# A change to a kernel

A Trainium2 kernel in raw Bass. Each change is traced through the code before it is run; then its result is given, and at the end why.

## The inputs

From the reference program:

~~~python
D_MODEL = 1024
BATCH = 1
SEQ = 256
DEPTH = 2
EPS = 1e-6
N_MEM = 256
MLSTM_HEADS = 4
MLSTM_DH = 128
MLSTM_W = MLSTM_HEADS * MLSTM_DH
MLSTM_CHUNK = 128
CONV_W = 4
M_INIT = -1e30
DIL_PATTERNS = ((128, 1), (512, 4), (2048, 16))
DIL_HEADS_PER_GROUP = 4
DIL_DH = 64
DIL_W = 3 * DIL_HEADS_PER_GROUP * DIL_DH
DIL_OUT_W = DIL_HEADS_PER_GROUP * DIL_DH
Q_BLOCK = 128
MEM_HEADS = 4
MEM_DH = 128
MEM_W = MEM_HEADS * MEM_DH
N_BRANCH = 3
IN_SPLITS = (MLSTM_W, MLSTM_W, MLSTM_W, MLSTM_W, 2 * MLSTM_HEADS, DIL_W, DIL_W, DIL_W, MEM_W, N_BRANCH * D_MODEL)
IN_COLS = 4 * MLSTM_W + 2 * MLSTM_HEADS + 3 * DIL_W + MEM_W + N_BRANCH * D_MODEL
D_FF = 11 * D_MODEL // 4
N_EXPERTS = 8
TOP_K = 2
D_FF_EXPERT = 7 * D_MODEL // 2
MOE_TOKEN_BLOCK = 128
N_DENSE = (DEPTH + 1) // 2
N_MOE = DEPTH // 2
kernel_name = 'hybrid_mlstm_dilated_memory_moe'
_drawn_inputs = setup_inputs
def setup_inputs(seed: int = 0) -> dict:
    key = jax.random.key(seed)
    ks = jax.random.split(key, 24)
    def nrm(k, shape, scale):
        return jax.random.normal(k, shape, jnp.float32) * scale
    def gain(k, shape):
        return 1.0 + 0.02 * jax.random.normal(k, shape, jnp.float32)
    b_i = nrm(ks[4], (DEPTH, MLSTM_HEADS), 0.1)
    b_f = 3.0 + nrm(ks[5], (DEPTH, MLSTM_HEADS), 0.5)
    return {
        'x': nrm(ks[0], (BATCH, SEQ, D_MODEL), 1.0),
        'mem': nrm(ks[1], (BATCH, N_MEM, D_MODEL), 1.0),
        'norm_mix': gain(ks[2], (DEPTH, D_MODEL)),
        'w_in': nrm(ks[3], (DEPTH, D_MODEL, IN_COLS), D_MODEL ** -0.5),
        'conv_qk': nrm(ks[6], (DEPTH, CONV_W, 2 * MLSTM_W), CONV_W ** -0.5),
        'b_gate_if': jnp.concatenate([b_i, b_f], axis=-1),
        'mlstm_norm': gain(ks[7], (DEPTH, MLSTM_W)),
        'norm_mem': gain(ks[8], (DEPTH, D_MODEL)),
        'w_mem_kv': nrm(ks[9], (DEPTH, D_MODEL, 2 * MEM_W), D_MODEL ** -0.5),
        'w_br_m': nrm(ks[10], (DEPTH, MLSTM_W, D_MODEL), MLSTM_W ** -0.5),
        'w_br_d': nrm(ks[11], (DEPTH, DIL_OUT_W, D_MODEL), DIL_OUT_W ** -0.5),
        'w_br_x': nrm(ks[12], (DEPTH, MEM_W, D_MODEL), MEM_W ** -0.5),
        'w_out': nrm(ks[13], (DEPTH, D_MODEL, D_MODEL), D_MODEL ** -0.5),
        'norm_ffn': gain(ks[14], (DEPTH, D_MODEL)),
        'ffn_w_gate': nrm(ks[15], (N_DENSE, D_MODEL, D_FF), D_MODEL ** -0.5),
        'ffn_w_up': nrm(ks[16], (N_DENSE, D_MODEL, D_FF), D_MODEL ** -0.5),
        'ffn_w_down': nrm(ks[17], (N_DENSE, D_FF, D_MODEL), D_FF ** -0.5),
        'moe_router': nrm(ks[18], (N_MOE, D_MODEL, N_EXPERTS), D_MODEL ** -0.5),
        'moe_w_gate': nrm(ks[19], (N_MOE, N_EXPERTS, D_MODEL, D_FF_EXPERT), D_MODEL ** -0.5),
        'moe_w_up': nrm(ks[20], (N_MOE, N_EXPERTS, D_MODEL, D_FF_EXPERT), D_MODEL ** -0.5),
        'moe_w_down': nrm(ks[21], (N_MOE, N_EXPERTS, D_FF_EXPERT, D_MODEL), D_FF_EXPERT ** -0.5),
        'norm_final': gain(ks[22], (D_MODEL,)),
    }
def setup_inputs(seed=0):
    import zlib
    import numpy as np
    out = dict(_drawn_inputs(seed))
    spreads = {}
    factors = {'mlstm_norm': 14.449, 'norm_mem': 8.0, 'norm_final': 7.981, 'norm_ffn': 4.315}
    for name, (base, spread) in spreads.items():
        noise = np.random.default_rng([zlib.crc32(name.encode()), seed]).standard_normal(out[name].shape)
        drawn = base * np.exp(spread * noise) if base else spread * noise
        out[name] = __import__('jax').numpy.asarray(drawn.astype(out[name].dtype))
    for name, factor in factors.items():
        out[name] = (out[name] * factor).astype(out[name].dtype)
    return out
~~~

## The kernel

This version passes the check below. Parts that the changes do not touch are left out, as marked.

~~~python
import concourse.bass as bass
from concourse import mybir
from contextlib import ExitStack
def hybrid_trunk(nc: bass.Bass, x_in, mem_in, norm_mix, w_in, conv_qk, b_gate_if, mlstm_norm, norm_mem,
                 w_mem_kv, w_br_m, w_br_d, w_br_x, w_out, norm_ffn, ffn_w_gate, ffn_w_up, ffn_w_down,
                 moe_router, moe_w_gate, moe_w_up, moe_w_down, norm_final, out):
    f32, f32r, i32 = mybir.dt.float32, mybir.dt.float32r, mybir.dt.int32
    ALU, ACT, AX = mybir.AluOpType, mybir.ActivationFunctionType, mybir.AxisListType
    P = 128
    S, D = x_in.shape[1], x_in.shape[2]
    L = w_in.shape[0]
    TT, KT = S // P, D // P
    NM = mem_in.shape[1]
    MH, MD = 4, 128
    MW = MH * MD
    XH, XD = 4, 128
    XW = XH * XD
    DG, DHG, DD = 3, 4, 64
    DW = DG * DHG * DD
    E = moe_router.shape[2]
# ... lines 21 to 33 left out
    MRAW, MHI = 7, 7
    AHEAD, MAHEAD = 3, 3
    HC = 512
# ... lines 37 to 45 left out
    def mixer_plan(l):
        mem = w_mem_kv[l]
        units = [(i * UC, "F", ("km", i)) for i in range(XW // UC)] + [(XW + i * UC, "T", ("vm", i)) for i in range(XW // UC)]
        for i, (c0, form, to) in enumerate(units):
# ... lines 50 to 56 left out
        def add(kind, c0, width, form):
# ... lines 58 to 86 left out
        for s, (c0, n, form, to) in enumerate(units):
            plan.append(("unit", dict(c=chunk(w, 0, KT, c0, n), form=form, to=to, l=l, ex=extras.pop(s, []), src="x")))
        assert not extras
        for pos, (b, wb, kt) in enumerate(((1, w_br_d[l], DHG * DD // P), (0, w_br_m[l], MW // P), (2, w_br_x[l], XW // P))):
# ... lines 91 to 119 left out
    NDC = len(chunks)
# ... lines 121 to 130 left out
    with ctx:
        base = (nc.sbuf_base + 31) // 32 * 32
        top = [base]
        def at(name, shape, dt=f32, off=None):
            size = 4
            for n in shape[1:]:
                size *= n
            if off is None:
                off = top[0]
                top[0] += (size + 31) // 32 * 32
            return nc.alloc_sbuf_tensor_at(name, shape, dt, offset=off)
# ... lines 142 to 144 left out
        o_xthi = top[0]
# ... lines 146 to 149 left out
        xn = at("x_normed", [P, TT, D])
        gain = at("gain", [P, D])
        o_xn, o_gain = o_x + TT * D * 4, o_x + 2 * TT * D * 4
        g0 = top[0]
        gates = at("gates", [P, 3, TT, D])
# ... lines 155 to 159 left out
        wml = at("mlstm_w", [P, MH, 3 * P], off=g0 + 16448)
        mthi = at("memT_hi", [P, KT, NM], f32r, off=g0)
# ... lines 162 to 167 stand in the diff
        hmT = [at("hmT_hi", [P, 4, S], f32r, off=r1), at("hmT_lo", [P, 4, S], f32r, off=r1 + 4 * S * 4)]
        r2 = top[0]
# ... lines 170 to 181 left out
        top[0] = max(top[0], r1 + 52 * 1024)
# ... lines 183 to 193 left out
        junk = at("junk", [P, TT, D], off=f0)
        sg = at("silu_g", [P, 2, HC], off=f0)
        hh = at("hidden", [P, 2, HC], off=f0 + 4096)
        hThi = at("hiddenT_hi", [P, 2, 4 * P], f32r, off=f0 + 8192)
        hTlo = at("hiddenT_lo", [P, 2, 4 * P], f32r, off=f0 + 12288)
        xehi = at("xe_hi", [P, KT, P], f32r, off=r1)
        xelo = at("xe_lo", [P, KT, P], f32r, off=r1 + 4096)
        yhi = at("y_hi", [P, D], f32r, off=r1 + 8192)
        ylo = at("y_lo", [P, D], f32r, off=r1 + 12288)
# ... lines 203 to 209 stand in the diff
        ident = at("ident", [P, P])
        identr = at("ident_r", [P, P], f32r)
        ones = at("ones", [P, P])
# ... lines 213 to 218 left out
        NCW, NROWS = L * 4 * 8, L * 4 * 8 + 3 * L * KT
        cwn = at("channel_rows", [NROWS, P], off=r1 + 2048)
# ... lines 221 to 251 left out
        ni8 = at("half_bits8", [P, TT * MH], i32)
        v8 = at("var8", [P, TT * MH])
# ... lines 254 to 261 stand in the diff
        eg = at("exp_logits", [P, TT, E])
        dg = at("gate_den", [P, TT])
        posm = at("position", [P, TT, E])
        tmx = at("most_tokens", [P, 1])
        tab = at("route_table", [P, E + 1, TT])
        gtab = at("gate_table", [P, E + 1, TT, 2], f32r)
        geg = at("gates_e", [P, TT, E])
# ... lines 269 to 274 left out
        assert top[0] <= nc.sbuf_usable_end, (top[0], nc.sbuf_usable_end)
        ps = nc.alloc_psum_tensor("ps", [P, 8, HC], f32)
        def sem(name):
            return ctx.enter_context(nc.semaphore(name))
        raw_loaded = [sem(f"raw_loaded{i}") for i in range(RAW)]
        moe_loaded = [sem(f"moe_loaded{i}") for i in range(MRAW)]
        hi_done, lo_done, chunk_used = sem("hi_done"), sem("lo_done"), sem("chunk_used")
        ident_made, bif_loaded = sem("ident_made"), sem("gate_bias_loaded")
        consts_loaded, consts_made, masks_made = sem("consts_loaded"), sem("consts_made"), sem("masks_made")
# ... lines 284 to 289 stand in the diff
        unit_done, unit_act, unit_dve = sem("unit_done"), sem("unit_read_act"), sem("unit_read_dve")
        conv_acc, conv_tanh, conv_done = sem("conv_acc"), sem("conv_tanh"), sem("conv_done")
        gate_done = sem("gates_done")
        if_neg, if_ln, logf = sem("neg_abs_ready"), sem("softplus_ready"), sem("log_f_ready")
        cum_psum, diag_ready, rows_psum, rows_read = sem("cum_psum"), sem("diag_ready"), sem("rows_psum"), sem("rows_read")
        em_in, em_ready, wml_ready = sem("m_row_ready"), sem("exp_neg_m_ready"), sem("mlstm_w_ready")
        s_mem, s_ml, s_d = sem("mem_scores"), sem("mlstm_scores"), sem("dil_scores")
        max_mem, max_d, d_masked = sem("mem_max"), sem("dil_max"), sem("dil_masked")
        p_mem, p_d, sw_ml = sem("mem_probs"), sem("dil_probs"), sem("mlstm_weighted")
        pt_psum, pt_ready = sem("probsT_psum"), sem("probsT_ready")
        mix_psum, mix_read = sem("mix_psum"), sem("mix_read")
        hm_ready = sem("h_m_ready")
# ... lines 302 to 311 stand in the diff
        m_yhi, m_gs = sem("moe_y_hi"), sem("moe_slot_gate")
        out_stored = sem("out_stored")
        gunits = []
        for kind, a in plan:
# ... lines 316 to 327 left out
        for kind, a in plan:
# ... lines 329 to 343 left out
        for kind, a in plan:
# ... lines 345 to 358 left out
        for kind, a in plan:
# ... lines 360 to 367 left out
        def narrow(c):
            kt, n_ = chunks[c][1:]
# ... lines 370 to 384 left out
        def evac(l, kind, i=None):
# ... lines 386 to 397 left out
        def _(eng):
# ... lines 399 to 412 left out
            def experts(r):
                with eng.Fori(0, E) as e:
                    for k, (kind, j, part) in enumerate(moe_chunks):
                        eng.wait_ge(chunk_used, e * EC + (NDC + r * E * EC + k - MRAW + 1))
                        w = {"g": moe_w_gate, "u": moe_w_up, "d": moe_w_down}[kind][0][bass.ds(e, 1)]
                        if kind == "d":
                            k0 = 4 * j + 2 * part
                            src = w[:, k0 * P:(k0 + 2) * P, 0:D]
                            dst = view(raw_moe[k % MRAW], D, 2)
                        else:
                            src = w[:, 4 * part * P:4 * (part + 1) * P, j * HC:(j + 1) * HC]
                            dst = view(raw_moe[k % MRAW], HC, 4)
# ... lines 425 to 437 left out
        def _(eng):
            n = [0]
            def link(ins):
                n[0] += 1
                ins.then_inc(pool_seq, 1)
                eng.wait_ge(pool_seq, n[0])
# ... lines 444 to 474 left out
            for l in range(1, L):
# ... lines 476 to 478 left out
                eng.dma_start(mln[:, :], mlstm_norm[l].partition_broadcast(P)).then_inc(mln_loaded, 16)
            eng.wait_ge(tr_psum, tr_ht[L - 1][4] + 1)
            eng.dma_start(gain[:, :], norm_ffn[L - 1].partition_broadcast(P)).then_inc(gain_loaded, 16)
            eng.wait_ge(merged_ready, 4 * L)
# ... lines 483 to 493 stand in the diff
            def link(ins):
                n[0] += 1
                ins.then_inc(act_seq, 1)
                eng.wait_ge(act_seq, n[0])
            def act(dst, src, func=ACT.Copy, **kw):
                return eng.activation(dst, src, func, **kw)
            def split_hi(c):
                if c >= NDC:
                    split_hi_moe(0, 0, c - NDC)
                    return
                kt, n_ = chunks[c][1:]
                eng.wait_ge(raw_loaded[c % RAW], 16 * (c // RAW + 1))
                if c >= HI:
                    eng.wait_ge(chunk_used, c - HI + 1)
                if n_ <= 2 * MH:
                    act(narrow(c)[:, :, 0, :], view(raw[c % RAW], n_, kt)).then_inc(hi_done, 1)
                    return
                act(hi[c % HI][:, 0:kt * n_], raw[c % RAW][:, 0:kt * n_]).then_inc(hi_done, 1)
            def split_hi_moe(r, e, m):
                eng.wait_ge(moe_loaded[m % MRAW], e * (16 * EC // MRAW) + 16 * (m // MRAW + 1 + r * E * EC // MRAW))
                eng.wait_ge(chunk_used, e * EC + (NDC + r * E * EC + m - MHI + 1))
# ... lines 515 to 521 left out
            def xt(a):
                dst = mthi if a["src"] == "mem" else xthi
# ... lines 524 to 530 left out
            def unit(a):
# ... lines 532 to 536 left out
                if kind in ("km", "qx", "qd", "kd"):
                    dst = {"km": kmT, "qx": qx, "qd": qd, "kd": kd}[kind]
                    act(dst[:, 2 * i:2 * i + 2, :], fm2).then_inc(unit_act, 1)
# ... lines 540 to 558 left out
                    link(act(ef[:, :, :], nab[:, :, :], ACT.Exp))
                    act(ef[:, :, :], ef[:, :, :], ACT.Ln, bias=1.0).then_inc(if_ln, 1)
# ... lines 561 to 569 stand in the diff
                pt = slots_mem * l + k + (XH if name[0] == "d" else 0)
                mix = mixes * l + k + {"m": 0, "d": XH + MH}.get(name[0], 0)
# ... lines 572 to 604 left out
                    act(probsT[:, :, :], ps[:, 5:8, 0:3 * P]).then_inc(pt_ready, 1)
                elif name == "ht":
# ... lines 607 to 618 stand in the diff
                elif kind == "unit":
                    unit(a)
                elif kind == "outproj" and a["q"] == 1:
                    for t in range(TT):
                        eng.wait_ge(unit_dve, read_count(a["u"] + t))
                        mean_square(xn, t, a["h"]).then_inc(squares, 1)
                elif kind == "gate":
                    p = a["p"]
                    eng.wait_ge(chunk_used, a["c"] + 1)
                    if p >= 2:
                        eng.wait_ge(hid_done, p - 1)
                    act(sg[:, p % 2, :], ps[:, (2 * p) % 4, :], ACT.Silu).then_inc(silu_done, 1)
                elif kind == "up":
                    p = a["p"]
                    eng.wait_ge(hid_done, p + 1)
                    if p >= 2:
                        eng.wait_ge(chunk_used, chunk_of["down", p - 2] + 1)
                    act(hThi[:, p % 2, :], hh[:, p % 2, :]).then_inc(hid_hi, 1)
            def hidden_hi(r, e, j):
                eng.wait_ge(m_tp, e * NJ + (r * E * NJ + j + 1))
                act(hThi[:, j % 2, :], ps[:, 4 + j % 2, :]).then_inc(m_thi, 1)
            def gathered_hi(r, e):
                eng.wait_ge(m_gath, e + (r * E + 1))
                act(xehi[:, :, :].rearrange("p k s -> p (k s)"), ps[:, 2:4, :].rearrange("p a b -> p (a b)"))\
                    .then_inc(m_xehi, 1)
            def experts(r):
# ... lines 645 to 647 left out
                with eng.Fori(0, E) as e:
                    act(warm[:, :], ident[:, 0:1], ACT.Silu)
                    for k, (kind, j, part) in enumerate(moe_chunks):
# ... lines 651 to 657 left out
                        if kind == "u" and part == 1 and j == 1:
                            eng.wait_ge(m_putp, e + (r * E + 1))
                            act(put[:, :, :].rearrange("p t s -> p (t s)"), ps[:, 5, 0:TT * P]).then_inc(m_put, 1)
# ... lines 661 to 670 left out
                    eng.wait_ge(chunk_used, e * EC + (NDC + (r * E + 1) * EC))
# ... lines 672 to 674 left out
                for i in range(4):
                    eng.wait_ge(m_added, (r + 1) * (E + 1) * 4 - 3 + i)
                    mean_square(junk, i % 2, i // 2).then_inc(m_squares, 1)
            eng.wait_ge(flag_ready, 1)
            over = eng.value_load(flag[0:1, 0:1], min_val=0, max_val=1)
            experts(0)
            with eng.If(over > 0):
                experts(1)
        @block.tensor
        def _(eng):
            def mm3(dst, a, b, first, last):
                eng.matmul(dst, a[0], b[0], start=first, stop=False)
                eng.matmul(dst, a[0], b[1], start=False, stop=False)
                return eng.matmul(dst, a[1], b[0], start=False, stop=last)
            def mm(dst, pairs):
                for i, (a, b) in enumerate(pairs):
                    last = eng.matmul(dst, a, b, start=i == 0, stop=i == len(pairs) - 1)
                return last
            def parts(pair, *index):
                return tuple(t[index] for t in pair)
            XT = (xthi, xtlo)
            def weights(c):
                kt, n_ = chunks[c][1:]
                return view(hi[c % HI], n_, kt), view(lo[c % RAW], n_, kt)
            def transposes(bank, src, ks):
                for i, k in enumerate(ks):
                    for t in range(TT):
                        last = eng.transpose(ps[:, bank, (i * TT + t) * P:(i * TT + t + 1) * P],
                                             src[:, t, k * P:(k + 1) * P], ident[:, :])
                last.then_inc(tr_psum, 1)
            def xt_part(a, first, k):
                if first and k % 2 == 0 and a.get("fresh") is not None:
                    eng.wait_ge(tr_lo, a["fresh"] + k // 2 + 1)
            def unit(a):
                c, u, l = a["c"], a["u"], a["l"]
                kt, n_ = chunks[c][1:]
# ... lines 711 to 713 left out
                if a["form"] == "F":
                    for f in range(n_ // P):
                        for k in range(kt):
                            xt_part(a, f == 0, k)
                            last = mm3(ps[:, u % 2, f * S:(f + 1) * S], parts(w, slice(None), k, slice(f * P, (f + 1) * P)),
                                       parts(xT, slice(None), k), k == 0, k == kt - 1)
                elif n_ <= 2 * MH:
                    w2 = narrow(c)
                    for t in range(TT):
                        o = t * 2 * n_
                        for k in range(kt):
                            xt_part(a, t == 0, k)
                            xk = parts(xT, slice(None), k, slice(t * P, (t + 1) * P))
                            both = w2[:, k, :, :].rearrange("p b n -> p (b n)")
                            if k == 0:
                                eng.matmul(ps[:, u % 2, o:o + 2 * n_], xk[0], both, start=True, stop=False)
                            last = eng.matmul(ps[:, u % 2, o:o + n_], xk[1], w2[:, k, 0, :], start=False, stop=False)
                            if k:
                                last = eng.matmul(ps[:, u % 2, o:o + 2 * n_], xk[0], both, start=False, stop=k == kt - 1)
                else:
                    for t in range(TT):
                        for k in range(kt):
                            xt_part(a, t == 0, k)
                            last = mm3(ps[:, u % 2, t * n_:(t + 1) * n_], parts(xT, slice(None), k, slice(t * P, (t + 1) * P)),
                                       parts(w, slice(None), k), k == 0, k == kt - 1)
                last.then_inc(chunk_used, 1)
                for name, k in a["ex"]:
                    extra(name, k, l, a)
            def extra(name, k, l, a):
                pt = slots_mem * l + k + (XH if name[0] == "d" else 0)
                mix = mixes * l + k + {"m": XH if name[:2] == "ml" else 0, "d": XH + MH}.get(name[0], 0)
                if name == "memA":
                    eng.wait_ge(unit_act, evac(l, "qx"))
                    if k >= 2:
# ... lines 748 to 751 left out
                elif name == "memC":
                    eng.wait_ge(p_mem, XH * l + k + 1)
                    if pt:
                        eng.wait_ge(pt_ready, pt)
                    pv = probs[:, k % 2, 0:2, :].rearrange("p a b -> p (a b)")
                    for i in range(4):
                        last = eng.transpose(ps[:, 5, i * P:(i + 1) * P], pv[:, i * P:(i + 1) * P], ident[:, :])
                    last.then_inc(pt_psum, 1)
                elif name == "memE":
                    eng.wait_ge(pt_ready, pt + 1)
                    if mix:
                        eng.wait_ge(mix_read, mix)
# ... lines 764 to 769 left out
                elif name == "cum":
                    eng.wait_ge(logf, l + 1)
                    mm(ps[:, 7, 0:MH], [(upper[:, :], lf[:, 0, :])])
                    mm(ps[:, 7, MH:2 * MH], [(ones[:, :], lf[:, 0, :]), (upper[:, :], lf[:, 1, :])]).then_inc(cum_psum, 1)
                elif name in ("brow", "mrow"):
                    n_ = 2 * l + (name == "mrow")
                    eng.wait_ge(diag_ready, n_ + 1)
                    eng.wait_ge(pt_ready, slots_mem * l + XH)
                    if n_:
                        eng.wait_ge(rows_read, n_)
# ... lines 780 to 809 left out
                elif name == "dT":
                    eng.wait_ge(p_d, DHG * l + k + 1)
                    eng.wait_ge(pt_ready, pt)
                    if not k:
                        eng.wait_ge(rows_read, 2 * l + 2)
                    for b in range(3):
                        for g in range(DG):
                            last = eng.transpose(ps[:, 5 + b, g * P:(g + 1) * P],
                                                 probs[:, k % 2, g, b * P:(b + 1) * P], ident[:, :])
                    last.then_inc(pt_psum, 1)
                elif name == "dE":
                    eng.wait_ge(pt_ready, pt + 1)
                    eng.wait_ge(mix_read, mix)
# ... lines 823 to 827 left out
                elif name == "ht":
# ... lines 829 to 837 left out
                    if HT_ORDER.index(k) >= 2:
                        eng.wait_ge(tr_lo, a["tr"][k] - 1)
                    transposes(ht_bank(k), src, ks)
            def keep_warm(n_, bank=3):
                for _ in range(n_):
                    eng.matmul(ps[:, bank, 0:P], ones[:, :], ones[:, :], start=True, stop=True)
            def normed_transposes(a):
                src, rd = (mem, rdm) if a["src"] == "mem" else (x, rdx)
                if a["n"] % 3 == 2:
                    keep_warm(16)
# ... lines 848 to 856 left out
                if a["n"] == 4:
                    eng.wait_ge(y_read, 4)
                for q in range(KT // 2):
                    for i in range(2):
                        for t in range(TT):
                            last = eng.matmul(ps[:, 4 + q, (i * TT + t) * P:(i * TT + t + 1) * P],
                                              src[:, t, (2 * q + i) * P:(2 * q + i + 1) * P], rd[:, t, :],
                                              start=True, stop=True)
                    last.then_inc(tr_psum, 1)
            eng.wait_ge(ident_made, 1)
            keep_warm(8)
            eng.wait_ge(consts_loaded, 64)
            eng.transpose(ps[:, 3, 0:NROWS], cwn[:, :], ident[0:NROWS, 0:NROWS]).then_inc(cw_psum, 1)
            for kind, a in plan:
                l = a.get("l")
                if kind == "xt":
                    normed_transposes(a)
                elif kind == "merged":
# ... lines 875 to 920 left out
                elif kind == "down":
                    p = a["p"]
                    eng.wait_ge(hid_lo, p + 1)
# ... lines 924 to 933 left out
            eng.wait_ge(route_sel, 1)
            mm(ps[:, 7, 0:E], [(upper_s[:, :], sel[:, 0, :])])
            mm(ps[:, 7, E:2 * E], [(ones[:, :], sel[:, 0, :]), (upper_s[:, :], sel[:, 1, :])])
            mm(ps[:, 7, 2 * E:3 * E], [(ones[:, :], sel[:, 0, :]), (ones[:, :], sel[:, 1, :])]).then_inc(route_pos, 1)
            def gather(r, e, first=False):
                if first:
                    keep_warm(12)
                eng.wait_ge(m_pick, e + (r * E + 1))
                if first:
# ... lines 943 to 949 stand in the diff
                for i in range(4):
                    h, t = i // 2, i % 2
                    if t == 0:
                        eng.wait_ge(m_y, e * 2 + (r * (E + 1) * 2 + h + 1))
                    if i >= 2:
                        eng.wait_ge(m_added, e * 4 + (r * (E + 1) * 4 + i - 1))
                    mm(ps[:, 4 + i % 2, :], [(put[:, t, :], v[:, h * HC:(h + 1) * HC]) for v in (yhi, ylo)])\
                        .then_inc(m_scat, 1)
            def hidden_T(r, e, j):
                eng.wait_ge(m_hid, e * NJ + (r * E * NJ + j + 1))
                for i in range(4):
                    last = eng.transpose(ps[:, 4 + j % 2, i * P:(i + 1) * P], hh[:, j % 2, i * P:(i + 1) * P], ident[:, :])
                last.then_inc(m_tp, 1)
            def experts_all(r):
                gather(r, 0, first=True)
                keep_warm(10, bank=1)
                with eng.Fori(0, E) as e:
                    eng.wait_ge(m_xelo, e + (r * E + 1))
                    for k in range(EC):
                        expert_chunk(r, e, k)
                        if k == EC - 4:
                            eng.wait_ge(m_tlo, e * NJ + (r * E * NJ + NJ - 2))
# ... lines 972 to 976 left out
            def expert_chunk(r, e, k):
                kind, j, part = moe_chunks[k]
                eng.wait_ge(lo_done, e * EC + (NDC + r * E * EC + k + 1))
                if kind == "d":
                    w = view(hi_moe[k % MHI], D, 2), view(lo_moe[k % MRAW], D, 2)
                    if part == 0:
                        eng.wait_ge(m_tlo, e * NJ + (r * E * NJ + j + 1))
# ... lines 984 to 1023 left out
        def _(eng):
            n = [0]
            def link(ins):
                n[0] += 1
                ins.then_inc(dve_seq, 1)
                eng.wait_ge(dve_seq, n[0])
            tt, ts, stt = eng.tensor_tensor, eng.tensor_scalar, eng.scalar_tensor_tensor
            def split_lo(c):
# ... lines 1032 to 1034 left out
                kt, n_ = chunks[c][1:]
# ... lines 1036 to 1063 left out
            def stats(n_):
                src, rd = (mem, rdm) if n_ == 0 else (x, rdx)
                if n_ % 3 != 2:
                    for t in range(TT):
                        if n_ < 2:
                            eng.wait_ge((x_loaded if n_ else mem_loaded)[t], 16)
# ... lines 1070 to 1072 left out
                else:
                    eng.wait_ge(squares, 4 * (n_ // 3 + 1))
# ... lines 1075 to 1077 left out
                for t in range(TT):
                    last = ts(rd[:, t, :], ident[:, :], rstd[:, t:t + 1], None, ALU.mult)
                last.then_inc(rstd_ready, 1)
            def xt(a):
                hi_, lo_ = (mthi, mtlo) if a["src"] == "mem" else (xthi, xtlo)
                for q in range(KT // 2):
                    eng.wait_ge(tr_hi, a["tr"] + q + 1)
                    for i in range(2):
                        k = 2 * q + i
# ... lines 1087 to 1094 stand in the diff
                            .then_inc(normed, 1)
            def conv(l, ci, u):
# ... lines 1097 to 1139 left out
            def extra(name, k, l, a):
# ... lines 1141 to 1147 left out
                elif name in ("memE", "dE"):
                    eng.wait_ge(mix_psum, mix + 1)
                    link(eng.reciprocal(rec[:, :], den[:, k % 2, :]))
                    dst, w_ = (hx, XD) if name == "memE" else (hd, DD)
# ... lines 1152 to 1164 left out
                elif name == "brow":
                    eng.wait_ge(rows_psum, 2 * l + 1)
                    heads = [ps[:, 5 + t, :].rearrange("p (h j) -> p h j", h=MH) for t in range(TT)]
                    cm = dmask[:, 0:1, 0:P].broadcast_to([P, MH, P])
# ... lines 1169 to 1177 left out
                elif name == "mrow":
                    eng.wait_ge(rows_psum, 2 * l + 2)
                    heads = [ps[:, 5 + t, :].rearrange("p (h j) -> p h j", h=MH) for t in range(TT)]
                    cm = maskT[:, :].unsqueeze(1).broadcast_to([P, MH, P])
# ... lines 1182 to 1203 left out
                elif name == "mlF":
# ... lines 1205 to 1214 left out
                    tt(hm[:, :, :], hm[:, :, :], so[:, :, :], ALU.mult).then_inc(hm_ready, 1)
                elif name in ("dS", "dR"):
                    eng.wait_ge(consts_made, 2)
                    for g in ((0, 1) if name == "dS" else (2,)):
                        eng.wait_ge(s_d, DG * (DHG * l + k) + g + 1)
                        tt(probs[:, k % 2, g, :], ps[:, 2 + g % 2, 0:3 * P], dmask[:, g, :], ALU.add).then_inc(d_masked, 1)
                    if name == "dR":
                        eng.wait_ge(d_masked, DG * (DHG * l + k + 1))
                        eng.tensor_reduce(mx[:, k % 2, 0:1], probs[:, k % 2, :, 0:P], AX.XY, ALU.max)
                        link(eng.tensor_reduce(mx[:, k % 2, 1:2], probs[:, k % 2, :, P:3 * P], AX.XY, ALU.max))
                        ts(nb[:, k % 2, :], mx[:, k % 2, :], -(DD ** -0.5), None, ALU.mult).then_inc(max_d, 1)
                elif name == "ht":
# ... lines 1227 to 1258 stand in the diff
                l = a.get("l")
                if "c" in a and a.get("pos") != 0:
                    split_lo(a["c"] + AHEAD)
                if kind == "split":
                    split_lo(a["m"])
                elif kind == "stats":
                    stats(a["n"])
                    if a["n"] == 0:
                        eng.wait_ge(cw_psum, 1)
                        eng.tensor_copy(cw[:, :], ps[:, 3, 0:NROWS]).then_inc(cw_ready, 1)
                        eng.wait_ge(cw_ready, 1)
                    if a["n"] == 1:
                        link(eng.tensor_copy(identr[:, :], ident[:, :]))
                        eng.wait_ge(consts_made, 1)
                        for g, dil in enumerate((4, 16)):
                            link(ts(diffm[:, g, :], diff[:, :], dil - 1, None, ALU.bitwise_and))
                            link(eng.tensor_copy(resid[:, g, :], diffm[:, g, :]))
                            link(ts(resid[:, g, :], resid[:, g, :], 0.5, NEG, ALU.is_gt, ALU.mult))
                        eng.memset(mx[:, :, :], 0.0).then_inc(masks_made, 1)
# ... lines 1278 to 1284 stand in the diff
                                                            for t in (xtlo, xthi)))
                elif kind == "unit":
                    unit(a)
                elif kind == "branch":
# ... lines 1289 to 1292 left out
                    for i, h in enumerate(a["halves"]):
                        for t in range(TT):
# ... lines 1295 to 1298 left out
                            dst = merged[:, t, cols] if a["pos"] == 0 else g_
                            tt(dst, ps[:, u % 2, :], g_, ALU.mult).then_inc(unit_dve, 1)
# ... lines 1301 to 1342 left out
            def hidden_lo(r, e, j):
                eng.wait_ge(m_thi, e * NJ + (r * E * NJ + j + 1))
                tt(hTlo[:, j % 2, :], ps[:, 4 + j % 2, :], hThi[:, j % 2, :].bitcast(f32), ALU.subtract).then_inc(m_tlo, 1)
            def scattered(r, e):
# ... lines 1347 to 1351 left out
            def experts(r):
# ... lines 1353 to 1359 left out
                with eng.Fori(0, E) as e:
                    for k, (kind, j, part) in enumerate(moe_chunks):
# ... lines 1362 to 1373 left out
                        if kind == "d" and part == 0 and j == 0:
                            eng.wait_ge(m_putp, e + (r * E + 1))
                            eng.tensor_copy(gs2[:, :], ps[:, 5, TT * P:TT * P + 2]).then_inc(m_gsp, 1)
                            eng.wait_ge(m_gsp, e + (r * E + 1))
                            tt(gs[:, :], gs2[:, 0:1], gs2[:, 1:2], ALU.add).then_inc(m_gs, 1)
# ... lines 1379 to 1388 left out
                    for h in range(2):
                        cols = slice(h * HC, (h + 1) * HC)
                        eng.wait_ge(m_yhi, e * 2 + (r * E * 2 + h + 1))
                        stt(ylo[:, cols], ps[:, 6 + h, :], gs[:, 0:1], yhi[:, cols].bitcast(f32),
                            ALU.mult, ALU.subtract).then_inc(m_y, 1)
                scattered(r, E)
                eng.wait_ge(m_squares, 4 * (r + 1))
            eng.wait_ge(flag_ready, 1)
            over = eng.value_load(flag[0:1, 0:1], min_val=0, max_val=1)
            experts(0)
# ... lines 1399 to 1405 stand in the diff
def kernel(**inputs):
# ... lines 1407 to 1421 left out
~~~

## The check

Each version is built for the chip and then run in the instruction-level simulator with its race detector on. The run must end, and the outputs must be finite and agree with the reference within bounds. A version can fail by a data race, a semaphore race, a deadlock, NaN or inf, wrong values, a read of memory that it has not written, or a refusal by the build. The simulator fills memory that was never written with NaN and refuses most reads of bytes that still belong to an earlier tile.

## Change 1, to the kernel above

~~~diff
--- before.py
+++ after.py
@@ -162,6 +162,7 @@
         mtlo = at("memT_lo", [P, KT, NM], f32r, off=g0 + KT * NM * 4)
         mem = at("mem", [P, TT, D], off=g0 + 2 * KT * NM * 4)
         VA = MD + 2
+        o_vaug = top[0]
         vaug = at("v_aug", [P, TT, MH, VA])
         r1 = top[0]
         qk = at("qk_mT", [P, 2 * MH, S])
@@ -203,7 +204,7 @@
         pick = at("pick", [P, TT, P], f32r, off=r1 + 16384)
         put = at("put", [P, TT, P], f32r, off=r1 + 17408)
         gain_f = at("gain_final", [P, D], off=o_xthi + KT * S * 4)
-        xnhi = at("x_normed_hi", [P, TT, D], f32r, off=o_xthi)
+        xnhi = [at(f"x_normed_hi{t}", [P, D], f32r, off=(o_vaug, o_gain)[t]) for t in range(TT)]
         xnlo = at("x_normed_lo", [P, TT, D], f32r, off=o_xn)
         dmask = at("dil_mask", [P, DG, 3 * P])
         maskT = at("causal_maskT", [P, P])
@@ -254,8 +255,8 @@
         n8 = at("newton8", [P, TT * MH])
         lg = at("logits", [P, TT, E])
         m1 = at("top1", [P, TT])
-        gt = at("greater", [P, E, E])
-        eq = at("equal", [P, E, E])
+        gt = at("greater", [P, TT, E, E])
+        eq = at("equal", [P, TT, E, E])
         lt = at("earlier", [P, E, E])
         cnt = at("rank", [P, TT, E])
         sel = at("selected", [P, TT, E])
@@ -284,6 +285,7 @@
         cw_psum, cw_ready = sem("conv_w_psum"), sem("conv_w_ready")
         x_loaded, mem_loaded = ([sem(f"{n_}_loaded{t}") for t in range(TT)] for n_ in ("x", "mem"))
         mem_reloaded = sem("mem_reloaded")
+        gain_f_loaded = sem("final_gain_loaded")
         gain_loaded, mln_loaded = sem("gain_loaded"), sem("mlstm_gain_loaded")
         rstd_ready, normed = sem("rstd_diag_ready"), sem("normed")
         tr_psum, tr_hi, tr_lo = sem("transposed"), sem("transposed_hi"), sem("transposed_lo")
@@ -302,10 +304,14 @@
         act_seq, dve_seq, pool_seq = sem("act_seq"), sem("dve_seq"), sem("pool_seq")
         merged_ready = sem("merged_ready")
         m_cur = sem("moe_route_now")
-        silu_done, hid_done, hid_hi, hid_lo, y_read = sem("silu_done"), sem("hidden_done"), sem("hidden_hi"), sem("hidden_lo"), sem("y_read")
-        route_exp, route_sel, route_pos, flag_ready = (sem(n) for n in ("route_exp", "route_selected", "route_pos", "flag_ready"))
-        m_silu, m_hid, m_tp, m_thi, m_tlo = (sem("moe_" + n) for n in ("silu", "hidden", "hiddenT_psum", "hiddenT_hi", "hiddenT_lo"))
-        m_pick, m_gath, m_xehi, m_xelo, m_putp, m_put, m_y, m_scat, m_added = (sem("moe_" + n) for n in ("pick", "gathered", "xe_hi", "xe_lo", "put_psum", "put", "y", "scattered", "added"))
+        silu_done, hid_done, hid_hi, hid_lo, y_read = (
+            sem(n) for n in ("silu_done", "hidden_done", "hidden_hi", "hidden_lo", "y_read"))
+        route_exp, route_sel, route_pos, flag_ready = (
+            sem(n) for n in ("route_exp", "route_selected", "route_pos", "flag_ready"))
+        m_silu, m_hid, m_tp, m_thi, m_tlo = (
+            sem("moe_" + n) for n in ("silu", "hidden", "hiddenT_psum", "hiddenT_hi", "hiddenT_lo"))
+        m_pick, m_gath, m_xehi, m_xelo, m_putp, m_put, m_y, m_scat, m_added = (
+            sem("moe_" + n) for n in ("pick", "gathered", "xe_hi", "xe_lo", "put_psum", "put", "y", "scattered", "added"))
         squares, m_squares = sem("mean_squares"), sem("moe_mean_squares")
         xn_hi, xn_lo = sem("x_normed_hi"), sem("x_normed_lo")
         m_gsp = sem("moe_slot_gate_parts")
@@ -483,11 +489,8 @@
             eng.memset(yhi[:, :].bitcast(f32), 0.0)
             eng.memset(ylo[:, :].bitcast(f32), 0.0).then_inc(m_y, 2)
             eng.memset(put[:, :, :].bitcast(f32), 0.0).then_inc(m_put, 1)
-            for t in range(TT):
-                eng.wait_ge(xn_hi, t + 1)
-                eng.tensor_tensor(xnlo[:, t, :], xn[:, t, :], xnhi[:, t, :].bitcast(f32), ALU.subtract).then_inc(xn_lo, 1)
             eng.wait_ge(chunk_used, NDC)
-            eng.dma_start(gain_f[:, :], norm_final.partition_broadcast(P)).then_inc(gain_loaded, 16)
+            eng.dma_start(gain_f[:, :], norm_final.partition_broadcast(P)).then_inc(gain_f_loaded, 16)
         @block.scalar
         def _(eng):
             n = [0]
@@ -561,9 +564,6 @@
                 if kind == "route":
                     eng.wait_ge(route_sel, 1)
                     act(eg[:, :, :], eg[:, :, :], ACT.Exp).then_inc(route_exp, 1)
-                    for t in range(TT):
-                        eng.wait_ge(normed, 2 * (t + 1))
-                        act(xnhi[:, t, :], xn[:, t, :]).then_inc(xn_hi, 1)
                 for name, k in a["ex"]:
                     extra(name, k, l, a)
             def extra(name, k, l, a):
@@ -607,12 +607,17 @@
                     _, _, dst, k0 = ht_src(k)
                     transposed_hi(a["tr"][k], ht_bank(k), dst[0][:, k0:k0 + 2, :].rearrange("p k s -> p (k s)"))
             for kind, a in plan:
-                if "c" in a:
+                if "c" in a and a["c"] != NDC - 1:
                     split_hi(a["c"] + AHEAD)
                 if kind == "split":
                     split_hi(a["m"])
                 elif kind == "xt":
                     xt(a)
+                    if a["n"] == 3 * L - 1:
+                        split_hi(NDC - 1 + AHEAD)
+                        for t in range(TT):
+                            eng.wait_ge(normed, 2 * TT)
+                            act(xnhi[t][:, :], xn[:, t, :]).then_inc(xn_hi, 1)
                 elif kind == "merged":
                     for q in range(KT // 2):
                         transposed_hi(a["tr"] + q, 4 + q, xthi[:, 2 * q:2 * q + 2, :].rearrange("p k s -> p (k s)"))
@@ -943,7 +948,7 @@
                     eng.wait_ge(xn_lo, TT)
                 for k in range(KT):
                     last = mm(ps[:, 2 + k // 4, (k % 4) * P:(k % 4 + 1) * P],
-                              [(v[:, t, k * P:(k + 1) * P], pick[:, t, :]) for t in range(TT) for v in (xnhi, xnlo)])
+                              [(v[:, k * P:(k + 1) * P], pick[:, t, :]) for t in range(TT) for v in (xnhi[t], xnlo[:, t, :])])
                 last.then_inc(m_gath, 1)
             def scatter(r, e):
                 eng.wait_ge(m_put, e + (r * (E + 1) + 1))
@@ -1087,8 +1092,8 @@
                         last = stt(lo_[:, k, :], ps[:, 4 + q, i * S:(i + 1) * S], gain_col(a["n"], k), hi_[:, k, :].bitcast(f32),
                                    ALU.mult, ALU.subtract)
                     last.then_inc(tr_lo, 1)
-            def normed_rows(i, gain_):
-                eng.wait_ge(gain_loaded, 16 * (i + 1))
+            def normed_rows(loaded, gain_):
+                eng.wait_ge(loaded, 16)
                 for t in range(TT):
                     for cols in (slice(0, HC), slice(HC, D)):
                         stt(xn[:, t, cols], x[:, t, cols], rstd[:, t:t + 1], gain_[:, cols], ALU.mult, ALU.mult)\
@@ -1227,32 +1232,34 @@
                     _, _, dst, k0 = ht_src(k)
                     transposed_lo(a["tr"][k], ht_bank(k), *(dst[i][:, k0:k0 + 2, :].rearrange("p k s -> p (k s)") for i in (1, 0)))
             def route(u):
+                for t in range(TT):
+                    eng.wait_ge(xn_hi, t + 1)
+                    tt(xnlo[:, t, :], xn[:, t, :], xnhi[t][:, :].bitcast(f32), ALU.subtract).then_inc(xn_lo, 1)
                 eng.wait_ge(unit_act, read_count(u))
                 link(tt(lg[:, :, :], two[:, :, 0:E], two[:, :, E:2 * E], ALU.add))
-                for t in range(TT):
-                    link(eng.tensor_reduce(m1[:, t:t + 1], lg[:, t, :], AX.X, ALU.max))
-                    others = lg[:, t, :].unsqueeze(1).broadcast_to([P, E, E])
-                    own = lg[:, t, :].unsqueeze(2).broadcast_to([P, E, E])
-                    tt(gt[:, :, :], others, own, ALU.is_gt)
-                    link(tt(eq[:, :, :], others, own, ALU.is_equal))
-                    link(tt(eq[:, :, :], eq[:, :, :], lt[:, :, :], ALU.mult))
-                    link(tt(gt[:, :, :], gt[:, :, :], eq[:, :, :], ALU.add))
-                    link(eng.tensor_reduce(cnt[:, t, :], gt[:, :, :], AX.X, ALU.add))
-                    link(ts(eg[:, t, :], lg[:, t, :], m1[:, t:t + 1], None, ALU.subtract))
+                others = lg[:, :, :].unsqueeze(2).broadcast_to([P, TT, E, E])
+                own = lg[:, :, :].unsqueeze(3).broadcast_to([P, TT, E, E])
+                eng.tensor_reduce(m1[:, :], lg[:, :, :], AX.X, ALU.max)
+                tt(gt[:, :, :, :], others, own, ALU.is_gt)
+                link(tt(eq[:, :, :, :], others, own, ALU.is_equal))
+                link(tt(eq[:, :, :, :], eq[:, :, :, :], lt[:, :, :].unsqueeze(1).broadcast_to([P, TT, E, E]), ALU.mult))
+                tt(eg[:, :, :], lg[:, :, :], m1[:, :].unsqueeze(2).broadcast_to([P, TT, E]), ALU.subtract)
+                link(tt(gt[:, :, :, :], gt[:, :, :, :], eq[:, :, :, :], ALU.add))
+                link(eng.tensor_reduce(cnt[:, :, :], gt[:, :, :, :], AX.X, ALU.add))
                 ts(sel[:, :, :], cnt[:, :, :], 1.5, None, ALU.is_lt).then_inc(route_sel, 1)
                 eng.wait_ge(route_sel, 1)
                 eng.wait_ge(route_exp, 1)
                 link(tt(eg[:, :, :], eg[:, :, :], sel[:, :, :], ALU.mult))
                 link(eng.tensor_reduce(dg[:, :], eg[:, :, :], AX.X, ALU.add))
                 link(eng.reciprocal(dg[:, :], dg[:, :]))
+                tt(geg[:, :, :], eg[:, :, :], dg[:, :].unsqueeze(2).broadcast_to([P, TT, E]), ALU.mult)
+                link(ts(cnt[:, :, :], sel[:, :, :], -1e6, 1e6, ALU.mult, ALU.add))
                 eng.wait_ge(route_pos, 1)
-                link(ts(cnt[:, :, :], sel[:, :, :], -1e6, 1e6, ALU.mult, ALU.add))
                 link(tt(posm[:, :, :], ps[:, 7, 0:TT * E].rearrange("p (t e) -> p t e", t=TT), cnt[:, :, :], ALU.add))
-                for t in range(TT):
-                    eng.tensor_copy(tab[:, 0:E, t], posm[:, t, :])
-                    link(ts(geg[:, t, :], eg[:, t, :], dg[:, t:t + 1], None, ALU.mult))
-                    link(eng.tensor_copy(gtab[:, 0:E, t, 0], geg[:, t, :]))
-                    link(tt(gtab[:, 0:E, t, 1], geg[:, t, :], gtab[:, 0:E, t, 0].bitcast(f32), ALU.subtract))
+                by_e = [v[:, :, :].rearrange("p t e -> p e t") for v in (posm, geg)]
+                eng.tensor_copy(tab[:, 0:E, :], by_e[0])
+                link(eng.tensor_copy(gtab[:, 0:E, :, 0], by_e[1]))
+                link(tt(gtab[:, 0:E, :, 1], by_e[1], gtab[:, 0:E, :, 0].bitcast(f32), ALU.subtract))
                 link(eng.tensor_reduce(tmx[:, :], ps[:, 7, 2 * E:3 * E], AX.X, ALU.max))
                 ts(flag[:, :], tmx[:, :], float(P) + 0.5, None, ALU.is_gt).then_inc(flag_ready, 1)
             for kind, a in plan:
@@ -1278,7 +1285,7 @@
                 elif kind == "xt":
                     xt(a)
                     if a["n"] == 3 * L - 1:
-                        normed_rows(0, gain)
+                        normed_rows(gain_loaded, gain)
                 elif kind == "merged":
                     for q in range(KT // 2):
                         transposed_lo(a["tr"] + q, 4 + q, *(t[:, 2 * q:2 * q + 2, :].rearrange("p k s -> p (k s)")
@@ -1399,7 +1406,7 @@
             with eng.If(over > 0):
                 experts(1)
             row_scale()
-            normed_rows(1, gain_f)
+            normed_rows(gain_f_loaded, gain_f)
 _INS = ['x', 'mem', 'norm_mix', 'w_in', 'conv_qk', 'b_gate_if', 'mlstm_norm', 'norm_mem', 'w_mem_kv', 'w_br_m', 'w_br_d',
         'w_br_x', 'w_out', 'norm_ffn', 'ffn_w_gate', 'ffn_w_up', 'ffn_w_down', 'moe_router', 'moe_w_gate', 'moe_w_up',
         'moe_w_down', 'norm_final']
~~~

### Trace

1. The diff, in order.
   - A new `o_vaug` records where `vaug` starts.
   - `xnhi` becomes two [P, D] tiles, one over `vaug` and one over `gain`; it used to sit at `o_xthi`.
   - `gt`/`eq` grow to [P, TT, E, E].
   - A new semaphore `gain_f_loaded`; other semaphore lines are only rewrapped.
   - Pool loses the `xnlo` subtraction; its final gain DMA signals the new semaphore.
   - ACT loses the `xnhi` copies after the route exponent and gains them in the `xt` with `n == 3L-1`, together with the split of chunk `NDC-1+AHEAD`.
   - The PE gather indexes `xnhi[t]`.
   - `normed_rows` takes a semaphore.
   - DVE `route` does the `xnlo` subtraction and is vectorised over t.

2. Sizes of the new `xnhi` tiles. Each is 1024*4 = 4096 bytes per partition. `vaug` is 2*4*130*4 = 4160 bytes, so tile 0 ends 64 bytes before `vaug` does and below `r1`. `gain` is [P, D], exactly 4096 bytes, so tile 1 covers it exactly, given `o_gain = o_x + 2 * TT * D * 4`. Both fit.

3. Does tile 1 overwrite `gain` while it is being read? The reader is `normed_rows(gain_loaded, gain)`: four `stt`, each `.then_inc(normed, 1)`. ACT runs `eng.wait_ge(normed, 2 * TT)`, that is 4, before either copy. With the older threshold of 2 for t=0, only half the reads would be over, but tile 0 does not lie on `gain` anyway. All four reads are complete before tile 1 is written, and no printed later line reads or loads `gain`: the last load is `norm_ffn[L - 1]`, and the final norm uses `gain_f`.

4. Does tile 0 overwrite live `vaug`? Its readers are the layer-1 mLSTM matmuls. Their results go through `hm`, the branch, the output projection and then the squares and `stats(5)` before DVE reaches `normed_rows`. ACT's wait on `normed` is downstream of that chain. Other aliases of those bytes, such as the value of `f0` and the raw and high MoE buffers, depend on lines left out. The printed overlays `xehi`, `yhi`, `pick` and `put` start at `r1` or above, past tile 0.

5. `split_hi` order. For c = NDC-2, `split_hi(NDC+1)` is issued as before. Item NDC-1 skips, and its `split_hi(NDC+2)` moves to the end of the last `xt`. Is that the item directly before the router unit? `narrow` takes widths up to 8, and the router with E = 8 is the last dense chunk, following that `xt`. So `hi_done` still rises in chunk order. The moved call is `split_hi_moe(0,0,2)`, waiting `moe_loaded[2] >= 16` and `chunk_used >= NDC+2-7+1 = NDC-4`. The loader's wait for k=2 is also `NDC-4`, so neither needs the router chunk.

6. Deadlock question: ACT now blocks on `normed` before the route unit. DVE's route to `normed` is `xt(a)`, needing `tr_hi` (posted by ACT's own `xt` just before), then `gain_loaded >= 16`. That load follows `tr_psum` on Pool, with no ACT work still to come. DVE next runs `split_lo(NDC+2)`, whose high half ACT issued before its `normed` wait. Then `route` waits `xn_hi` 1 and 2; ACT posts both before its route unit, and only afterwards waits `route_sel`. No cycle in the printed waits.

7. The subtraction: `tt(xnlo[:, t, :], xn[:, t, :], xnhi[t]...)`. `xnlo` lies at `o_xn`, on `xn` itself, in place with equal offsets; a two-tensor fp32 SBUF operation cannot enter a two-port mode by the Trainium skill's VectorE page, so elements go in one ascending stream. ACT's read of `xn[:, t]` is over at `xn_hi = t+1`. PE waits `xn_lo >= TT`, which DVE raises to 2. Both operands start at partition 0, so the quadrant hang does not arise.

8. Removing the Pool block takes its `xn_hi` waits with it. What follows there is `wait_ge(chunk_used, NDC)` and the DMA into `o_xthi + 8192`, the `xtlo` bytes. The router unit, their last PE reader, has incremented by then. The first half of the old area is simply no longer written. `gain_loaded` gets a single 16 for its one wait, and `gain_f_loaded` gets 16 for the final one: no ambiguous count.

9. Vectorised ranks, indices. `others[t,i,j] = lg[t,j]`, `own[t,i,j] = lg[t,i]`, so `gt` is 1 where j beats i; reducing the last axis gives the rank of i. `lt.unsqueeze(1)` repeats over t. For t=0 and t=1 these equal the old loop's values. Patterns have a partition dim plus three free dims; one tensor operand at a time is zero-step, as with the passing broadcast operands. `gt` and `eq` add 512 bytes together, a small growth.

10. Missing `link` calls in that run. `m1` and `gt` are written unlinked, then `eq` is linked. The skill warns that a direct DVE read-after-write can be stale, and that one intervening DVE operation removes it. `m1` is read by the `eg` subtraction, after `gt`, the linked `eq` and a second linked `eq`. `gt` is read after both of those waits. `eg` is followed by linked `gt` and linked `cnt`, then `sel` posts `route_sel`; ACT's exponent therefore comes after the `eg` write in the same FIFO queue.

11. Later lines. `geg` is unlinked, the following `cnt` is linked, then `posm` is linked; `geg` is first read after both. `cnt` is rewritten after `wait_ge(route_sel, 1)`, so the `sel` read is finished. `posm` reads PSUM bank 7 after `route_pos`, and takes only one PSUM input. `tab[:, e, t] = posm[t, e]`; `gtab` part 0 is linked before part 1 subtracts it. For e=0,t=0 and e=7,t=1 the transposed view gives `posm[0,0]` and `posm[1,7]`, as before. Consumers follow `flag_ready`, after two further linked operations.

12. PE gather: pairs are (xnhi[0], pick 0), (xnlo 0, pick 0), (xnhi[1], pick 1), (xnlo 1, pick 1), the old order. At k=7 the slice is 896:1024, inside D. Its order behind ACT's writes comes through DVE's `xn_hi` wait and then `xn_lo`.

13. No fault appears. The riskiest access is the ACT write of `xnhi[1]` over `gain`, closed by `eng.wait_ge(normed, 2 * TT)`; the remaining uncertainty is an unseen alias of `vaug` or `gain` during the MoE phase. The forecast is a pass.

Verdict before the run: it passes the check (chance of passing: 81 in 100).

### Result

The version passed the check.

## Why change 1 passed

A near version failed with a semaphore race:

~~~text
SemaphoreRace: Pool (I-1096) increments semaphore 127:gain_loaded from 16 to 32 and is not ordered after DVE (I-12138)'s wait for it >= 16, which can be met by Pool (I-1090) (incremented it to 16) and also by this update: on hardware the wait may pass after either.
~~~

From that version to this one (the hunks that bear on the fault; 13 others are left out):

~~~diff
--- before.py
+++ after.py
@@ -286,4 +286,5 @@
         x_loaded, mem_loaded = ([sem(f"{n_}_loaded{t}") for t in range(TT)] for n_ in ("x", "mem"))
         mem_reloaded = sem("mem_reloaded")
+        gain_f_loaded = sem("final_gain_loaded")
         gain_loaded, mln_loaded = sem("gain_loaded"), sem("mlstm_gain_loaded")
         rstd_ready, normed = sem("rstd_diag_ready"), sem("normed")
@@ -486,5 +491,5 @@
             eng.memset(put[:, :, :].bitcast(f32), 0.0).then_inc(m_put, 1)
             eng.wait_ge(chunk_used, NDC)
-            eng.dma_start(gain_f[:, :], norm_final.partition_broadcast(P)).then_inc(gain_loaded, 16)
+            eng.dma_start(gain_f[:, :], norm_final.partition_broadcast(P)).then_inc(gain_f_loaded, 16)
         @block.scalar
         def _(eng):
@@ -1094,6 +1093,6 @@
                                    ALU.mult, ALU.subtract)
                     last.then_inc(tr_lo, 1)
-            def normed_rows(i, gain_):
-                eng.wait_ge(gain_loaded, 16 * (i + 1))
+            def normed_rows(loaded, gain_):
+                eng.wait_ge(loaded, 16)
                 for t in range(TT):
                     for cols in (slice(0, HC), slice(HC, D)):
@@ -1287,5 +1286,5 @@
                     xt(a)
                     if a["n"] == 3 * L - 1:
-                        normed_rows(0, gain)
+                        normed_rows(gain_loaded, gain)
                 elif kind == "merged":
                     for q in range(KT // 2):
@@ -1408,5 +1407,5 @@
                 experts(1)
             row_scale()
-            normed_rows(1, gain_f)
+            normed_rows(gain_f_loaded, gain_f)
 _INS = ['x', 'mem', 'norm_mix', 'w_in', 'conv_qk', 'b_gate_if', 'mlstm_norm', 'norm_mem', 'w_mem_kv', 'w_br_m', 'w_br_d',
         'w_br_x', 'w_out', 'norm_ffn', 'ffn_w_gate', 'ffn_w_up', 'ffn_w_down', 'moe_router', 'moe_w_gate', 'moe_w_up',
~~~

The easiest break is `gain_loaded`. In the passing kernel Pool raised it twice, to 16 for `norm_ffn` and to 32 for `norm_final`. Between them Pool sat in `eng.wait_ge(xn_hi, t + 1)`; ACT posted `xn_hi` only after `normed`, which DVE raises after its own wait for 16. That chain kept the second increment behind the first wait.

The change removes this Pool block. What is left, `eng.wait_ge(chunk_used, NDC)`, comes from PE, and the printed router unit waits on `tr_lo`, which DVE's `xt` posts before `normed_rows`. So nothing printed puts that count after DVE's wait, or after the first load's increment. The near version kept `.then_inc(gain_loaded, 16)` there, and its message says it: Pool I-1096 takes the semaphore from 16 to 32, unordered after DVE I-12138's wait for 16.

This version signals `gain_f_loaded`, and `normed_rows(loaded, gain_)` waits 16 on the semaphore passed in. Each semaphore then has one increment and one wait. The rule: a wait must not be meetable by an increment that is ordered neither after it nor after the increments it counts.

On a chip. No chip run of this version is shown, and a pass in the simulator leaves that open.

The trace in hindsight. Step 8 decided it: it notes that the removed block takes its `xn_hi` waits along and that each semaphore gets a single 16. It does not say that those waits had ordered the old second increment.

Step 9 is false in "one tensor operand at a time is zero-step": in `gt` and the first `eq`, both `others` and `own` are broadcast, so both are zero-step.

Step 4 (readers of `vaug`), step 5 (the item before the router unit, and `hi_done` order) and step 11 ("Consumers follow `flag_ready`") rest partly on left-out lines. The pass settles, for the simulator only, the open doubt about an unseen alias of `vaug` or `gain`, and the moved split.

To carry over. When a change removes a block that waited between two increments of one semaphore, check what still orders the later increment after the wait for the earlier count, or after the earlier increment; a separate semaphore per load, as here, removes the question.
